# A change to a kernel

A Trainium2 kernel in Tile. Each change is traced through the code before it is run; then its result is given, and at the end why.

## The inputs

From the reference program:

~~~python
D_MODEL = 1024
BATCH = 1
SEQ = 256
DEPTH = 2
GRID_W = 64
CTX_LEN = 256
N_MIXERS = 2
S5_H = 16
S5_G = D_MODEL // S5_H
S5_P = 64
DT_MIN, DT_MAX = 1e-3, 1e-1
POOL_WINDOWS = (2, 4, 8, 16)
POOL_G = len(POOL_WINDOWS)
POOL_DG = D_MODEL // POOL_G
N_EXPERTS = 16
N_EXPERT_GROUPS = 4
EXPERTS_PER_GROUP = N_EXPERTS // N_EXPERT_GROUPS
TOP_K = 2
D_FF = 1024
N_S5_LAYERS = (DEPTH + 1) // 2
N_POOL_LAYERS = DEPTH // 2
DN_ALPHA = (2 * DEPTH) ** 0.25
DN_BETA = (8 * DEPTH) ** -0.25
LN_EPS = 1e-5
kernel_name = 'hybrid_s5_pool_moe_dit'
_drawn_inputs = setup_inputs
def setup_inputs(seed: int = 0) -> dict:
    key = jax.random.key(seed)
    ks = jax.random.split(key, 26)
    f32 = jnp.float32
    def nrm(k, shape, s):
        return jax.random.normal(k, shape, f32) * s
    D, G, P, H, E, F = D_MODEL, S5_G, S5_P, S5_H, N_EXPERTS, D_FF
    n_idx = jnp.arange(P, dtype=f32)
    return {
        'x': nrm(ks[0], (BATCH, SEQ, D), 1.0),
        'c': nrm(ks[1], (BATCH, D), 1.0),
        'ctx': nrm(ks[2], (BATCH, CTX_LEN, D), 1.0),
        'c_ctx': nrm(ks[3], (D,), 1.0),
        'mod_w': nrm(ks[4], (DEPTH, D, 6 * D), 0.5 * D ** -0.5),
        'mod_b': nrm(ks[5], (DEPTH, 6 * D), 0.02),
        'ln_g': 1.0 + nrm(ks[6], (DEPTH, 2, D), 0.02),
        'ln_b': nrm(ks[7], (DEPTH, 2, D), 0.02),
        's5_lam_re': -0.5 + nrm(ks[8], (N_S5_LAYERS, 2, G, P), 0.01),
        's5_lam_im': math.pi * n_idx + nrm(ks[9], (N_S5_LAYERS, 2, G, P), 0.01),
        's5_log_dt': jax.random.uniform(ks[10], (N_S5_LAYERS, 2, G), f32, math.log(DT_MIN), math.log(DT_MAX)),
        's5_b_re': nrm(ks[11], (N_S5_LAYERS, 2, G, P, H), (2 * H) ** -0.5),
        's5_b_im': nrm(ks[12], (N_S5_LAYERS, 2, G, P, H), (2 * H) ** -0.5),
        's5_c_re': nrm(ks[13], (N_S5_LAYERS, 2, G, H, P), P ** -0.5),
        's5_c_im': nrm(ks[14], (N_S5_LAYERS, 2, G, H, P), P ** -0.5),
        's5_d': nrm(ks[15], (N_S5_LAYERS, D), 1.0),
        's5_w_val': nrm(ks[16], (N_S5_LAYERS, D, D), DN_BETA * D ** -0.5),
        's5_w_gate': nrm(ks[17], (N_S5_LAYERS, D, D), D ** -0.5),
        'pool_w': nrm(ks[18], (N_POOL_LAYERS, POOL_G, POOL_DG, POOL_DG), DN_BETA * POOL_DG ** -0.5),
        'pool_scale': 1.0 + nrm(ks[19], (N_POOL_LAYERS, D), 0.02),
        'router_w': nrm(ks[20], (D, E), D ** -0.5),
        'router_b': nrm(ks[21], (E,), 0.01),
        'moe_w_gate': nrm(ks[22], (DEPTH, E, D, F), D ** -0.5),
        'moe_w_up': nrm(ks[23], (DEPTH, E, D, F), D ** -0.5),
        'moe_w_down': nrm(ks[24], (DEPTH, E, F, D), DN_BETA * F ** -0.5),
    }
def setup_inputs(seed=0):
    import zlib
    import numpy as np
    out = dict(_drawn_inputs(seed))
    spreads = {}
    factors = {'ctx': 64.0,
     'c_ctx': 64.0,
     'mod_b': 3.007,
     's5_lam_re': 64.0,
     's5_lam_im': 49.224,
     's5_log_dt': 64.0,
     's5_b_re': 64.0,
     's5_b_im': 64.0,
     's5_c_re': 64.0,
     's5_c_im': 64.0,
     's5_w_gate': 3.102,
     'pool_scale': 78.056,
     'router_b': 7.971}
    for name, (base, spread) in spreads.items():
        noise = np.random.default_rng([zlib.crc32(name.encode()), seed]).standard_normal(out[name].shape)
        drawn = base * np.exp(spread * noise) if base else spread * noise
        out[name] = __import__('jax').numpy.asarray(drawn.astype(out[name].dtype))
    for name, factor in factors.items():
        out[name] = (out[name] * factor).astype(out[name].dtype)
    return out
~~~

## The kernel

This version passes the check below. Parts that the changes do not touch are left out, as marked.

~~~python
import math
from contextlib import ExitStack, nullcontext
import numpy as np
import concourse.bass as bass
import concourse.tile as tile
from concourse import mybir
F32 = mybir.dt.float32
I32 = mybir.dt.int32
AF = mybir.ActivationFunctionType
OP = mybir.AluOpType
AX = mybir.AxisListType
PSUM = bass.MemoryType.PSUM
NE = 16
ALPHA = 4.0 ** 0.25
EPS = 1e-5
LAYER = 12 * NE
WINDOWS = (2, 4, 8, 16)
MOD_BUFS = 6
PLAN = ("z1 S5 W0 m W1 m t0 W2 m z0 t1 m l6 S6 t2 m l7 S7 W3 m x0 m r0 r1 r2 r3 g0 "
        "m r4 r5 r6 r7 g1 t3 m u0 x1 m r8 r9 m r10 r11 g2 r12 r13 m r14 r15 g3 u1")
SLOTS = 19
G1, A2, B2, G2, LG0, LB0, LG1, LB1 = range(8)
A1, B1 = 16, 17
CONST = (("ident", 128), ("tri", 128), ("ones", 128), ("iota", 64), ("jlt", 16),
         ("rowmask", 32), ("rowscale", 1), ("fold", 4),
         ("pickl", 131), ("pickc", 131), ("eye16", 16))
COFF = {}
# ... lines 28 to 31 left out
CW, CK = _o, COFF["pickl"][0]
def constants():
    p = np.arange(128)
    c = {}
    c["ident"] = np.eye(128)
    c["tri"] = p[:, None] < p[None, :]
    c["ones"] = np.ones((128, 128))
    c["iota"] = np.broadcast_to(np.arange(64), (128, 64))
    c["jlt"] = np.broadcast_to((np.arange(4)[None, :] < np.arange(4)[:, None]).reshape(16), (128, 16))
    h = p % 16
# ... lines 42 to 46 left out
    c["rowscale"] = np.where(np.isin(p % 32, [LG0, LB0, LG1, LB1, 8 + LG0, 8 + LB0]), ALPHA, 1.0).astype(np.float32)
    rows = [[A2, B2], [A1, B1], [8 + A2, 8 + B2]]
    c["fold"] = np.stack([np.isin(p % 32, t) for t in rows] + [p % 32 != 8 + G1], 1)
    out = np.concatenate([np.asarray(c[n], np.float32).reshape(128, w) for n, w in CONST], 1)
    return np.ascontiguousarray(out)
def pool_matrices():
    def box(n, k):
        t = np.arange(n)
        lo = np.clip(t - k // 2, 0, n)
        hi = np.clip(t + k - k // 2, 0, n)
        m = (t[None, :] >= lo[:, None]) & (t[None, :] < hi[:, None])
        return m / (hi - lo)[:, None]
# ... lines 59 to 65 left out
def layouts(a):
    o = {}
    A = lambda n: np.asarray(a[n])
    x, ctx = A("x")[0], A("ctx")[0]
    xr = x.reshape(32, 8, 64, 16)
    xu = np.concatenate([t[:, ::-1].transpose(1, 3, 2, 0) for t in (ctx.reshape(32, 8, 64, 16), xr)], 3).reshape(128, 8, 512)
    o["xr"] = x.reshape(32, 8, 1024).transpose(1, 0, 2).reshape(2, 128, 1024).transpose(1, 0, 2)
    o["cc"] = np.stack([A("c")[0].reshape(8, 128).T, A("c_ctx").reshape(8, 128).T], 1)
    par = lambda v: v.reshape(2, 2, 16, 2, 64).transpose(3, 4, 1, 0, 2).reshape(128, 64)
    ld = np.broadcast_to(A("s5_log_dt")[0][:, :, None], (2, 64, 64))
    o["lam"] = np.stack([par(A("s5_lam_re")[0]), par(A("s5_lam_im")[0]), par(ld)], 1)
    mat = lambda names, order: np.stack([A(n)[0].reshape(order[0]).transpose(order[1]) for n in names], 1)
    bb = mat(("s5_b_re", "s5_b_im"), ((2, 8, 4, 2, 64, 16), (3, 4, 1, 0, 2, 5))).reshape(2, 2, 64, 8, 128)
    cm = mat(("s5_c_re", "s5_c_im"), ((2, 8, 4, 2, 16, 64), (3, 5, 1, 0, 2, 4))).reshape(2, 2, 64, 8, 128)
    fl = lambda m: m.transpose(0, 2, 3, 1, 4).reshape(128, 8, 256)
    o["pk"] = np.concatenate([xu, fl(bb), fl(cm)], 2).transpose(1, 0, 2)
    o["dq"] = A("s5_d")[0].reshape(8, 128).T
    mw, mb = A("mod_w"), A("mod_b")
    mws, mbs = [], []
    for i in range(2):
        w = mw[i].reshape(8, 128, 6, 1024)
        b = mb[i].reshape(6, 1024)
        if i == 0:
            w, b = w.copy(), b.copy()
            w[:, :, :2] = w[:, :, :2].reshape(8, 128, 2, 64, 16).transpose(0, 1, 2, 4, 3).reshape(8, 128, 2, 1024)
            b[:2] = b[:2].reshape(2, 64, 16).transpose(0, 2, 1).reshape(2, 1024)
        mws.append(w.reshape(8, 128, 3, 2, 4, 256).transpose(2, 0, 1, 4, 3, 5).reshape(3, 8, 128, 2048))
        mbs.append(b.reshape(3, 2, 4, 256).transpose(0, 2, 1, 3).reshape(3, 4, 512))
    o["mw"] = np.stack(mws)
    o["mb"] = np.stack(mbs).reshape(24, 512)
    g, b = A("ln_g"), A("ln_b")
    v = np.zeros((4, 32, 256), np.float32)
    for i in range(2):
        for r, t in ((LG0, g[i, 0]), (LB0, b[i, 0]), (LG1, g[i, 1]), (LB1, b[i, 1])):
            v[:, 8 * i + r] = t.reshape(4, 256)
    for r, t in ((A2, g[0, 0]), (B2, b[0, 0]), (A1, g[0, 1]), (B1, b[0, 1]), (8 + A2, g[1, 0]), (8 + B2, b[1, 0]), (8 + G1, A("pool_scale")[0])):
        v[:, r] = t.reshape(4, 256)
    o["vec"] = v.reshape(128, 256)
    glu = lambda w: w.reshape(2, 8, 4, 16, 4, 256).transpose(4, 1, 3, 0, 2, 5).reshape(4, 128, 2048)
    o["glu"] = np.stack([glu(A("s5_w_gate")[0]), glu(A("s5_w_val")[0])])
    o["pw"] = A("pool_w")[0].reshape(8, 128, 256).transpose(1, 0, 2).reshape(128, 2, 1024)
    o["rw"] = A("router_w").reshape(8, 128, 16).transpose(1, 0, 2)
    o["rb"] = np.broadcast_to(A("router_b"), (128, 16))
    o["wg"], o["wu"], o["wd"] = A("moe_w_gate"), A("moe_w_up"), A("moe_w_down")
    o["cst"] = constants()
    o["qm"] = pool_matrices()
    return {k: np.ascontiguousarray(v) for k, v in o.items()}
class Kernel:
    def __init__(s, tc, d, out):
        s.tc, s.nc, s.d, s.out = tc, tc.nc, d, out
    def pool(s, name, bufs=1, **kw):
        return s.stack.enter_context(s.tc.tile_pool(name=name, bufs=bufs, **kw))
    def t2(s, name):
        return s.work.tile([128, 512], F32, tag="t2", name=name, bufs=13)
    def slab(s, name):
        s.nslab += 1
        return s.big.tile([128, 2, 1024], F32, tag=f"big{s.nslab % SLOTS}", name=name)
    def bank(s, tag="m"):
        return s.ps.tile([128, 512], F32, tag=tag, name="ps_" + tag, bufs=2 if tag == "m" else 1)
    def run(s):
        nc, tc = s.nc, s.tc
        with ExitStack() as s.stack:
            s.keep = s.pool("keep")
            s.ps = s.pool("ps", space=PSUM)
            s.small()
            with ExitStack() as st:
                s.mixer_s5(st)
            s.accp = s.pool("accp", space=PSUM)
            s.work = s.pool("work", reuse_waits="tile")
            s.big = s.pool("big", reuse_waits="tile")
            s.nslab = s.nload = 0
            s.W = []
# ... lines 138 to 143 left out
    def small(s):
        nc = s.nc
        s.cst = s.keep.tile([128, CK], F32, name="cst")
        s.C = {n: s.cst[:, a:b] for n, (a, b) in COFF.items() if b <= CK}
        s.vec = [s.keep.tile([128, 256], F32, name=f"vec{i}") for i in range(2)]
        s.cond = [s.keep.tile([128, 8, 32], F32, name=f"cond{i}") for i in range(2)]
        s.shift = s.keep.tile([128, 256], F32, name="shift")
        s.rw = s.keep.tile([128, 8, 16], F32, name="rw")
        s.rb = s.keep.tile([128, 16], F32, name="rb")
    def mod_setup(s):
        nc = s.nc
        for i, t in enumerate(s.cond):
            nc.scalar.activation(t[:, :, 0:16], s.cc[:, 0, :, None].to_broadcast([128, 8, 16]), AF.Silu)
            nc.scalar.activation(t[:, :, 16:32], s.cc[:, 1 - i, :, None].to_broadcast([128, 8, 16]), AF.Silu)
    def mod_step(s, i, p, k):
        nc = s.nc
        w = s.mod_tiles(s.d["mw"][i, p, k])
        def go(ps):
            for q in range(4):
                c = 4 * (3 * i + p) + q
                if k == 0:
                    nc.tensor.matmul(ps[32 * q:32 * q + 32], s.C["ident"][0:24, c:c + 1].to_broadcast([24, 32]), s.mb, start=True, stop=False, skip_group_check=True)
                last = nc.tensor.matmul(ps[32 * q:32 * q + 32], s.cond[i][:, k, :], w[q], start=False, stop=k == 7, skip_group_check=True)
            return last
        return go
    def mod_halves(s, src):
        w = []
        for h in range(2):
            t = s.mp.tile([128, 1024], F32, tag="mw", name="mw", bufs=MOD_BUFS)
            s.fetch(t, src[:, 1024 * h:1024 * h + 1024])
            w += [t[:, 0:512], t[:, 512:1024]]
        return w
    def mod_big(s, src):
        t = s.slab("mod").rearrange("p a b -> p (a b)")
        s.nc.sync.dma_start(t, src)
        return [t[:, 512 * q:512 * q + 512] for q in range(4)]
# ... lines 180 to 195 left out
    def fetch(s, dst, src):
        with s.behind(s.fetched):
            s.fetched = s.nc.sync.dma_start(dst, src)
    def behind(s, ins):
        return nullcontext() if ins is None else s.tc.issue_after(ins.ins)
    def mod_go(s, pe=None, act=None, n=1):
        for _ in range(n):
            try:
                s.mods.send((pe, act))
            except StopIteration:
                return
        return s.mod_last
    def mod_start(s):
        nc = s.nc
        nc.scalar.dma_start(s.vec[0], s.d["vec"])
        nc.scalar.dma_start(s.rw, s.d["rw"])
        nc.scalar.dma_start(s.rb, s.d["rb"])
        nc.gpsimd.tensor_scalar(s.vec[0], s.vec[0], s.C["rowscale"], None, op0=OP.mult)
        nc.gpsimd.tensor_copy(s.vec[1], s.vec[0])
    def mod_fold(s, i, p, ps, act):
        A, P = s.nc.scalar, s.nc.gpsimd
        vec, m, t = s.vec[i], [ps[:, 0:256], ps[:, 256:512]], s.mod_vec()
        with s.behind(act):
            def put(row, v):
                A.activation(t[:, 0], v, AF.Copy, scale=s.C["rowmask"][:, row:row + 1])
                return t[:, 0], OP.add
            def fold(v, j, bias=1.0):
                A.activation(t[:, 1], v, AF.Identity, scale=j, bias=bias)
                return t[:, 1], OP.mult
# ... lines 225 to 233 left out
    def spread(s, row, n, tag="m", ps=None):
        ps = s.bank(tag) if ps is None else ps
        for q in range(2):
            r = 32 * (2 * n + q) + row
            s.nc.tensor.matmul(ps[:, q * 256:(q + 1) * 256], s.C["ident"][:, r:r + 1].to_broadcast([128, 128]), s.vec[row >= 8], start=True, stop=True)
        return ps
    def columns(s, rows, name):
        n = len(rows)
        ps = s.bank("m")
        idt = s.C["ident"].rearrange("p (q r) -> p q r", r=32)
        for half in range(2):
            s.nc.tensor.matmul(ps[:, half * 4 * n:(half + 1) * 4 * n], s.vec[rows[0] >= 8][:, half * 128:(half + 1) * 128], idt[:, :, rows[0]:rows[0] + n], start=True, stop=True)
        t = s.work.tile([128, n, 8], F32, tag=name, name=name)
        s.nc.vector.tensor_copy(t.rearrange("p v (q h) -> p h q v", h=2), ps[:, 0:8 * n].rearrange("p (h q v) -> p h q v", h=2, q=4))
        return t
    def exp(s, T, out, x):
        v = s.nc.vector
        xc, t, r, q = T("e0"), T("e1"), T("e2"), T("e3")
        ti = s.tp.tile([128, 64], I32, tag="ei", name="ei")
# ... lines 253 to 270 left out
        rest, src = 2 * math.pi, x
# ... lines 272 to 278 left out
        def horner(o, cf):
            v.tensor_scalar(o, z, cf[0], None, op0=OP.mult)
            for c in cf[1:]:
                v.scalar_tensor_tensor(o, o, c, z, op0=OP.add, op1=OP.mult)
# ... lines 283 to 290 left out
    def mixer_s5(s, st):
        nc, tc, C = s.nc, s.tc, s.C
        v, P = nc.vector, nc.gpsimd
        p1, pe, pf, s.mp, pu = [st.enter_context(tc.tile_pool(name="s5" + n, bufs=1)) for n in "aefmu"]
        lam = p1.tile([128, 3, 64], F32, name="lam")
        s.fetched = nc.sync.dma_start(lam, s.d["lam"])
        s.cc = p1.tile([128, 2, 8], F32, name="cc")
        nc.scalar.dma_start(s.cc, s.d["cc"])
        S = p1.tile([128, 64, 2, 2, 2, 16], F32, name="S")
        dq = p1.tile([128, 8], F32, name="dq")
        coef = p1.tile([128, 5, 2, 2, 2, 32], F32, name="coef")
        dd = p1.tile([128, 8, 16], F32, name="dd")
        pw = pe.tile([128, 3, 9, 64], F32, name="pw")
        bz = pe.tile([128, 6, 2, 2, 4, 2, 16], F32, name="bz")
        nc.gpsimd.memset(bz, 0.0)
        sel = pe.tile([128, 2, 2, 64], F32, name="sel")
        U = pu.tile([128, 64, 64], F32, name="U")
        s.mod_setup()
        s.mod_tiles = s.mod_halves
        s.mod_vec = lambda: s.mp.tile([128, 2, 256], F32, tag="mv", name="mv")
        pr = ExitStack()
        pc = pr.enter_context(tc.tile_pool(name="s5r", bufs=1, side="right"))
        G = pc.tile([128, 3, 9, 64], F32, name="G")
        px = pr.enter_context(tc.tile_pool(name="s5x", space=PSUM, bufs=2))
        pd = st.enter_context(tc.tile_pool(name="s5d", bufs=1, space=bass.MemoryType.DRAM))
        st2 = ExitStack()
        p0 = st2.enter_context(tc.tile_pool(name="s5t", bufs=1, side="right"))
        s.tp = p0
        s.mb = p1.tile([24, 512], F32, name="mb")
        nc.scalar.dma_start(s.mb, s.d["mb"])
        nc.scalar.dma_start(s.cst, s.d["cst"][:, 0:CK])
        cst = pe.tile([128, CW - CK], F32, name="cst5")
        nc.scalar.dma_start(cst, s.d["cst"][:, CK:])
        C.update({n: cst[:, a - CK:b - CK] for n, (a, b) in COFF.items() if a >= CK})
        def part(ch):
            s.fetch(U[:, 8 * ch:8 * ch + 8].rearrange("p g c -> p (g c)"), s.d["pk"][ch][:, 0:512])
            t = pc.tile([128, 256], F32, tag="pb", name="pb", bufs=3)
            s.fetch(t, s.d["pk"][ch][:, 512:768])
            return t
        def second(ch):
            t = pe.tile([128, 256], F32, tag="pl", name="pl", bufs=5)
            s.fetch(t, s.d["pk"][ch][:, 768:1024])
            return t
# ... lines 334 to 342 left out
        T = lambda n: p0.tile([128, 64], F32, tag="t_" + n, name="t_" + n)
# ... lines 344 to 355 left out
        def big(tag, w):
            t = p0.tile([128, 9 * 64], F32, tag=tag, name=tag)
            return t[:, 0:w * 64].rearrange("p (a b) -> p a b", b=64)
        def cmul(orr, oi, a, b, w):
            x1, x2 = big("c0", w), big("c1", w)
            v.tensor_tensor(x1, a[0], b[0], OP.mult)
            v.tensor_tensor(x2, a[1], b[1], OP.mult)
            y1, y2 = big("c2", w), big("c3", w)
            v.tensor_tensor(y1, a[0], b[1], OP.mult)
            v.tensor_tensor(y2, a[1], b[0], OP.mult)
            v.tensor_tensor(orr, x1, x2, OP.subtract)
            v.tensor_tensor(oi, y1, y2, OP.add)
# ... lines 368 to 372 left out
        den, nr, fr, fi, t2 = T("den"), T("nr"), T("fr"), T("fi"), T("t2")
# ... lines 374 to 391 left out
        p2 = pr.enter_context(tc.tile_pool(name="s5b", bufs=1, side="right", reuse_waits="tile"))
        def factor(i, r, im):
            r, im = [x.rearrange("p (f c) -> p f c", f=2) for x in (r, im)]
            P.tensor_copy(coef[:, i, :, 0], r[:, :, None].to_broadcast([128, 2, 2, 32]))
            P.tensor_copy(coef[:, i, :, 1, 0], im)
            P.tensor_scalar(coef[:, i, :, 1, 1], im, -1.0, None, op0=OP.mult)
# ... lines 398 to 411 left out
        sh = [128, 4, 9, 16]
        sh2 = [128, 4, 8, 16]
        def cols(ch, d):
            c = 32 * (ch // 4) + 16 * d + 4 * (ch % 4)
            return slice(c, c + 4)
        def modulated(ch):
            uc = U[:, 8 * ch:8 * ch + 8, 0:32]
            v.tensor_tensor(uc, uc, sel[:, 0, 1, 8 * ch:8 * ch + 8, None].to_broadcast([128, 8, 32]), OP.mult)
            v.tensor_tensor(uc, uc, sel[:, 0, 0, 8 * ch:8 * ch + 8, None].to_broadcast([128, 8, 32]), OP.add)
            for g in range(8 * ch, 8 * ch + 8):
                nc.scalar.activation(U[:, g, 32:64], U[:, g, 32:64], AF.Identity, bias=sel[:, 1, 0, g:g + 1], scale=sel[:, 1, 1, g:g + 1])
        def states(hf):
            Sf = S.rearrange("p t f r d g -> p t f (r d g)")[:, :, hf]
            for i in range(5):
# ... lines 426 to 429 left out
                for a in range(0, n, 4):
                    m = min(n, 4)
                    tr = p1.tile([128, 4, 2, 64], F32, tag="tr", name="tr", bufs=2)[:, 0:m]
# ... lines 433 to 440 left out
            for t in range(31, 62):
                pq = p1.tile([128, 2, 2, 32], F32, tag=f"pq{hf}", name="pq")
# ... lines 443 to 449 left out
        def fill(ch):
            if ch > 4:
                next(scans[0])
        def added(ch, pk):
            hf, g0 = ch // 4, 4 * (ch % 4)
            bb = pk.rearrange("p (r d g h) -> p r d g h", r=2, d=2, g=4)
            x2 = pc.tile([128, 2, 2, 4, 16], F32, tag="xb", name="xb", bufs=2)
            v.tensor_tensor(x2[:, 0], bb[:, 0], bb[:, 1], OP.add)
            v.tensor_tensor(x2[:, 1], bb[:, 1], bb[:, 0], OP.subtract)
            for d in range(2):
                col = cols(ch, d)
                def gs(r):
                    a = G[:, r, :, col] if d == 0 else G[:, r, ::-1, col]
                    return a.rearrange("p s g -> p g s")[:, :, :, None].to_broadcast(sh)
                wide = lambda t: t[:, :, None, :].to_broadcast(sh)
                k1 = p2.tile(sh, F32, tag="k1", name="k1", bufs=2)
                w1 = p2.tile([128, 2] + sh[1:], F32, tag="w1", name="w1", bufs=2)
# ... lines 467 to 479 left out
                sp = px.tile([128, 512], F32, tag="sp", name="sp")
                for r in range(2):
                    tp = px.tile([128, 512], F32, tag="tp", name="tp") if r else s.bank("m")
                    for g in range(4):
                        nc.tensor.transpose(tp[:, g * 128:(g + 1) * 128], w1[:, r, g, 1 - d:9 - d].rearrange("p s h -> p (s h)"), C["ident"])
                    wt = p2.tile([128, 512], F32, tag="w1t", name="w1t", bufs=4)
# ... lines 486 to 501 left out
        def factors(ch, pk):
            cm = pk.rearrange("p (r d g h) -> p r d g h", r=2, d=2, g=4)
            x2 = pe.tile([128, 2, 2, 4, 16], F32, tag="xc", name="xc")
            P.tensor_tensor(x2[:, 0], cm[:, 0], cm[:, 1], OP.subtract)
            P.tensor_tensor(x2[:, 1], cm[:, 0], cm[:, 1], OP.add)
            if ch == 0:
                w = s.keep.tile([128, 2, 2] + sh2[1:], F32, tag="xh", name="w2_0")
            else:
                w = (pf if ch < 4 else pu if ch < 6 else p3).tile([128, 2, 2] + sh2[1:], F32, name=f"w2_{ch}")
            w2.append(w)
            for d in range(2):
                e = P
                col = cols(ch, d)
                def as_(r):
                    a = pw[:, r, 0:8, col] if d == 0 else pw[:, r, 7::-1, col]
                    return a.rearrange("p s g -> p g s")[:, :, :, None].to_broadcast(sh2)
                wide = lambda t: t[:, :, None, :].to_broadcast(sh2)
                k1 = pe.tile(sh2, F32, tag="q1", name="q1")
# ... lines 520 to 524 left out
        def lags(ch):
# ... lines 526 to 534 left out
                nc.tensor.matmul(kp[32 * g:32 * g + 32, 112:128], C["ident"][:, 32 * g:32 * g + 32], dd[:, ch], start=False, stop=True, skip_group_check=True)
            ka = pe.tile([128, 240], F32, tag="ka", name="ka", bufs=2)
            kas.append((nc.scalar.copy(ka, kp[:, 0:240]), ka))
            return last
        def spill(ch, act=None):
            dst = kd[ch // 2][ch % 2]
            if act is None:
                s.fetch(dst, kas[ch][1])
            else:
                with s.behind(act):
                    nc.scalar.dma_start(dst, kas[ch][1])
        def windows(qt):
            t = p3.tile([128, 16, 128], F32, tag="tz", name="tz", bufs=2)
            for i in range(8):
                s.fetch(t[16 * i:16 * i + 16], kd[qt][:, :, 16 * i:16 * i + 128].rearrange("c (g h) x -> h (c g) x", h=16))
            tz.append(t)
        def within(qt):
            for g in range(16):
                q, mq = g % 4, 4 * qt + g // 4
                last = nc.tensor.matmul(y[qt][32 * q:32 * q + 32, (mq % 4) * 128:(mq % 4 + 1) * 128], U[:, 16 * qt + g, 32:64], tz[qt][:, g], start=mq % 4 == 0, stop=False, skip_group_check=True)
            return last
        tz, kas = [], []
        kd = [pd.tile([2, 128, 240], F32, name=f"kd{qt}") for qt in range(4)]
        modulated(0)
        for ch in range(8):
# ... lines 560 to 572 left out
            if ch < 5:
                if ch == 0:
                    a8 = [pw[:, 0, 8], pw[:, 1, 8]]
                else:
                    sq = p1.tile([128, 8, 64], F32, tag="tr", name="sq", bufs=2)
# ... lines 578 to 585 left out
        yp = st.enter_context(tc.tile_pool(name="s5y", bufs=1, space=PSUM))
        y = [yp.tile([128, 512], F32, name=f"y{i}") for i in range(4)]
        p3 = st.enter_context(tc.tile_pool(name="s5c", bufs=1, side="right", reuse_waits="tile"))
        X = [S.rearrange("p t f r d g -> p (t f r d g)")[:, 0:2048].rearrange("p (m k) -> p m k", k=32), U[:, :, 0:32]]
        def cleared(d):
            for g2 in range(2):
                rows = slice(64 * g2, 64 * g2 + 64)
                x = X[d][rows, 32 - 32 * g2:64 - 32 * g2].rearrange("p m (a b) -> p m a b", a=2)
                act = nc.scalar.copy(x, bz[rows, 0, 0, 0, 0, 1 - g2][:, None, None].to_broadcast([64, 32, 2, 16]))
            return act
        def collected(hf, d, t0, t1, e):
            for g2 in range(2):
                rows = slice(64 * g2, 64 * g2 + 64)
                x = X[d][rows, 32 * g2:32 * g2 + 32].rearrange("p c (r g) -> p c r g", r=2)
                x = (x[:, ::-1] if d else x)[:, t0:t1]
                ins = (nc.scalar.copy if e else v.tensor_copy)(x, S[rows, 31 + t0:31 + t1, hf, :, d])
            return ins
        def readout(mq):
            for d in range(2):
                for r in range(2):
                    for h in range(2):
                        gp = 2 * mq + h
                        k = 16 * r + gp % 16
                        last = nc.tensor.matmul(y[mq // 4][64 * h:64 * h + 64, (mq % 4) * 128:(mq % 4 + 1) * 128], X[d][:, :, k],
                                                w2[gp // 4][:, d, r, gp % 4].rearrange("p s h -> p (s h)"), start=False, stop=d == 1 and r == 1, skip_group_check=True)
            return last
        def gelu(b):
            return nc.scalar.activation(yg[:, :, 4 * b:4 * b + 4].rearrange("p j m h -> p m j h"), y[b].rearrange("p (m j h) -> p m j h", m=4, j=8), AF.Gelu_apprx_tanh)
        def turned(hf):
            for q in range(4):
                rows = slice(32 * q, 32 * q + 32)
                p = s.bank("m")[:, 0:256]
                for j in range(8):
                    nc.tensor.transpose(p[:, 32 * j:32 * j + 32], yg[rows, j, 8 * hf:8 * hf + 8].rearrange("p m h -> p (m h)"), C["ident"][rows, 32 * q:32 * q + 32])
                (nc.scalar.copy if q % 2 else v.tensor_copy)(s.yT[:, 4 * hf + q], p)
# ... lines 621 to 627 left out
        yg = p3.tile([128, 8, 16, 16], F32, tag="tz", name="yg", bufs=2)
        s.yT = s.keep.tile([128, 8, 256], F32, tag="xh", name="yT")
# ... lines 630 to 649 left out
    def glu(s):
# ... lines 651 to 658 left out
        for tb in range(2):
# ... lines 660 to 668 left out
        for tb in range(2):
# ... lines 670 to 685 left out
        with s.behind(act):
            nc.scalar.activation(s.work.tile([1, 1], F32, tag="rs0", name="rs")[0:1], s.C["ones"][0:1, 0:1], AF.Sqrt)
# ... lines 688 to 690 left out
    def gauge(s, tb, after=None):
        nc, work, v = s.nc, s.work, s.nc.vector
        st = work.tile([128, 2, 6], F32, tag=f"st{tb}", name="st")
        mv = work.tile([128, 2], F32, tag=f"mv{tb}", name="mv")
        rs = work.tile([128, 1], F32, tag=f"rs{tb}", name="rs")
# ... lines 696 to 703 left out
    def norm(s):
        nc, work, v = s.nc, s.work, s.nc.vector
        s.xh = s.keep.tile([128, 2, 1024], F32, tag="xh", name="xh")
        nm = work.tile([128, 1], F32, tag="nm", name="nm")
        m, rs = s.gauge(0)
        v.scalar_tensor_tensor(nm, m, -1.0, rs, op0=OP.mult, op1=OP.mult)
        for n in range(2):
            cols = slice(n * 512, (n + 1) * 512)
            nc.scalar.activation(s.xh[:, 0, cols], s.part(0, n), AF.Identity, bias=nm, scale=rs)
        m, rs = s.gauge(1)
        for n in range(2):
            cols = slice(n * 512, (n + 1) * 512)
            v.tensor_scalar(s.xh[:, 1, cols], s.part(1, n), m, rs, op0=OP.subtract, op1=OP.mult)
    def scales(s, row):
        return [s.spread(row, n, t) for n, t in enumerate("gu")]
    def quarters(s):
        s.acc = [[s.accp.tile([128, 512], F32, tag=f"acc{tb}{n}", name="acc") for n in range(2)] for tb in range(2)]
        s.part = lambda tb, n: s.acc[tb][n]
    def accumulate(s, row):
        s.quarters()
        for tb in range(2):
            for q in range(4):
                r = 32 * q + row
                s.nc.tensor.matmul(s.acc[tb][q // 2][:, (q % 2) * 256:(q % 2 + 1) * 256], s.C["ident"][:, r:r + 1].to_broadcast([128, 128]), s.vec[row >= 8], start=q % 2 == 0, stop=False, skip_group_check=True)
    def residual(s, row):
        for n in range(2):
            a = s.spread(row, n)
            for tb in range(2):
                x = s.t2("x")
                s.nc.vector.tensor_tensor(x, s.xh[:, tb, n * 512:(n + 1) * 512], a, OP.mult)
                s.nc.tensor.matmul(s.acc[tb][n], s.C["ident"], x, start=False, stop=False, skip_group_check=True)
    def finish_prepare(s):
        t = s.slab("fab")
        s.fab = [t[:, i, n * 512:(n + 1) * 512] for i in range(2) for n in range(2)]
        for i, row in enumerate((LG1, LB1)):
            for n, ps in enumerate(s.scales(8 + row)):
                s.nc.scalar.copy(s.fab[2 * i + n], ps)
    def finish(s):
        nc, v, P = s.nc, s.nc.vector, s.nc.gpsimd
        a, b = s.fab[:2], s.fab[2:]
        o = s.out.rearrange("(c b j) d -> b j c d", b=2, j=4)
        out = s.keep.tile([128, 2, 1024], F32, tag="xh", name="out")
        cols = [slice(n * 512, (n + 1) * 512) for n in range(2)]
        g0 = s.gauge(0)
        nm = s.work.tile([128, 1], F32, tag="nm", name="nm")
# ... lines 749 to 760 left out
        for tb, n in ((0, 0), (1, 0), (0, 1), (1, 1)):
# ... lines 762 to 794 left out
        for tb in range(2):
# ... lines 796 to 801 left out
    def load(s, upto):
        while s.nload < min(upto, 2 * LAYER + 2):
            n = s.nload
            s.nload += 1
            t = s.slab(f"w{n}")
            s.W.append(t)
            if n == LAYER:
                src = s.d["qm"]
            elif n == LAYER + 1:
                src = s.d["pw"]
            else:
                i, n = (0, n) if n < LAYER else (1, n - LAYER - 2)
                e, k, q = n // 12, n // 4 % 3, n % 4
                src = s.d[("wg", "wu", "wd")[k]][i, e, 256 * q:256 * q + 256].rearrange("(k p) n -> p k n", p=128)
            if s.nload == 2 * LAYER + 2:
                s.nc.sync.dma_start(t[:, 0], src[:, 0])
                t, src = t[:, 1], src[:, 1]
            s.loaded = s.nc.sync.dma_start(t, src)
    def prepare(s, i):
        nc, work = s.nc, s.work
        v = nc.vector
        ab = s.columns([8 * i + A2, 8 * i + B2], f"ab{i}")
        s.AB[i] = ab
        s.rwa = work.tile([128, 9, 16], F32, tag="rwa", name="rwa")
        v.memset(s.rwa[:, 8], 0.0)
        v.tensor_tensor(s.rwa[:, 0:8], s.rw, ab[:, 0, :, None].to_broadcast([128, 8, 16]), OP.mult)
        ps = s.bank("m")
        for k in range(8):
            nc.tensor.matmul(ps[:, 0:16], ab[:, 1, k:k + 1].to_broadcast([128, 128]), s.rw[:, k, :], start=k == 0, stop=k == 7)
        s.rba = work.tile([128, 16], F32, tag="rba", name="rba")
        v.tensor_tensor(s.rba, ps[:, 0:16], s.rb, OP.add)
    def gains(s, i):
        nc, work = s.nc, s.work
        ps = s.bank("m")
        for q in range(4):
            r = 32 * q + 8 * i + G2
            nc.tensor.matmul(ps[64 * (q // 2):64 * (q // 2) + 64, (q % 2) * 256:(q % 2 + 1) * 256], s.C["ident"][:, r:r + 1].to_broadcast([128, 64]), s.vec[i], start=True, stop=True, skip_group_check=True)
        s.gain = work.tile([128, 512], F32, tag="gain", name="gain")
        nc.scalar.copy(s.gain, ps)
        ps = s.bank("m")
        for q in range(4):
            r = 32 * q + 8 * i + G2
            nc.tensor.matmul(ps[32 * q:32 * q + 32, 0:256], s.C["ident"][:, r:r + 1].to_broadcast([128, 32]), s.vec[i], start=True, stop=True, skip_group_check=True)
        s.gain4 = work.tile([128, 256], F32, tag="gain4", name="gain4")
        nc.scalar.copy(s.gain4, ps[:, 0:256])
    def route(s, shift):
        nc, work, C = s.nc, s.work, s.C
        hT = []
        for k in range(8):
            if k % 2 == 0:
                p = s.bank("mmgu"[k // 2])
            for tb in range(2):
                last = nc.tensor.transpose(p[:, (k % 2) * 256 + tb * 128:][:, :128], s.xh[:, tb, k * 128:(k + 1) * 128], C["ident"])
            if k % 2 == 1:
                t = s.t2("hT")
                (nc.vector.tensor_copy if k % 4 == 1 else nc.scalar.copy)(t, p)
                hT.append(t.rearrange("p (k t) -> p k t", k=2))
        lq = s.bank("m")[:, 0:256]
        s.mod_go(last, None, 2)
        for k in range(8):
            q = 32 * (k % 4)
            nc.tensor.matmul(lq[q:q + 32], s.rwa[:, k:k + 2].rearrange("p a b -> p (a b)"), hT[k // 2][:, k % 2], start=k < 4, stop=k >= 4, skip_group_check=True)
        lt = s.t2("lt")[:, 0:256]
        nc.vector.tensor_copy(lt, lq)
        lp = s.bank("m")
        for tb in range(2):
            last = nc.tensor.matmul(lp[:, tb * 16:tb * 16 + 16], lt[:, tb * 128:(tb + 1) * 128], C["rowmask"][:, 0:16], start=True, stop=True)
        with s.behind(last):
            s.accumulate(shift)
        s.mod_go(last, None, 4)
        T = lambda n, shape: work.tile([128] + shape, F32, tag="r_" + n, name="r_" + n)
        v = nc.vector
        l = T("l", [2, 16])
        v.tensor_tensor(l, lp[:, 0:32].rearrange("p (a b) -> p a b", a=2), s.rba[:, None, :].to_broadcast([128, 2, 16]), OP.add)
        mx = T("mx", [2])
        v.tensor_reduce(mx, l, axis=AX.X, op=OP.max)
        v.tensor_tensor(l, l, mx[:, :, None].to_broadcast([128, 2, 16]), OP.subtract)
        ex = T("ex", [2, 16])
        nc.scalar.activation(ex, l, AF.Exp)
# ... lines 881 to 885 left out
        def rank(x, n, nm):
            a = x[:, :, None, :].to_broadcast([128, n, 4, 4])
            b = x[:, :, :, None].to_broadcast([128, n, 4, 4])
            t = work.tile([128, 256], F32, tag="aTb", name="rank")[:, 0:32 * n]
            gt, eq = [t[:, 16 * n * j:16 * n * j + 16 * n].rearrange("p (a i j) -> p a i j", i=4, j=4) for j in range(2)]
            v.tensor_tensor(gt, a, b, OP.is_gt)
            v.tensor_tensor(eq, a, b, OP.is_equal)
            v.tensor_tensor(eq, eq, C["jlt"].rearrange("p (i j) -> p i j", i=4)[:, None].to_broadcast([128, n, 4, 4]), OP.mult)
            v.tensor_tensor(gt, gt, eq, OP.add)
            c = T("c" + nm, [n, 4])
            v.tensor_reduce(c, gt, axis=AX.X, op=OP.add)
            return c
# ... lines 898 to 908 left out
        M = T("M", [8, 4])
        v.tensor_tensor(M, m, bb, OP.mult)
        M2 = M.rearrange("p (a g) b -> p a (g b)", a=2)
        rp = s.bank("m")
        nc.tensor.matmul(rp[:, 0:16], C["tri"], M2[:, 0], start=True, stop=True)
        nc.tensor.matmul(rp[:, 16:32], C["ones"], M2[:, 0], start=True, stop=False)
        nc.tensor.matmul(rp[:, 16:32], C["tri"], M2[:, 1], start=False, stop=True)
        nc.tensor.matmul(rp[:, 32:48], C["ones"], M2[:, 0], start=True, stop=False)
        nc.tensor.matmul(rp[:, 32:48], C["ones"], M2[:, 1], start=False, stop=True)
        s.rm = T("rm", [2, 16])
        v.scalar_tensor_tensor(s.rm.rearrange("p a b -> p (a b)"), rp[:, 0:32], 1.0, M.rearrange("p a b -> p (a b)"), op0=OP.add, op1=OP.mult)
        v.tensor_scalar(s.rm, s.rm, 1.0, None, op0=OP.subtract)
        s.cnt = work.tile([1, 16], I32, tag="cnt", name="cnt")
        v.tensor_copy(s.cnt, rp[0:1, 32:48])
        v.tensor_tensor(ws, ws, bb, OP.mult)
        den = T("den", [2])
# ... lines 925 to 928 left out
    def dispatch(s, p):
        nc, work, C, v = s.nc, s.work, s.C, s.nc.vector
        sh = [128, 2, 2, 64]
        P = work.tile(sh, F32, tag="P", name="P", bufs=2)
        PW = work.tile(sh, F32, tag="PW", name="PW", bufs=2)
        pick = lambda t: t[:, :, 2 * p:2 * p + 2, None].to_broadcast(sh)
        v.tensor_tensor(P, C["iota"][:, None, None, :].to_broadcast(sh), pick(s.rm), OP.is_equal)
        v.tensor_tensor(PW, P, pick(s.Wt), OP.mult)
        XT = []
        for h in range(2):
            xp = s.bank("m").rearrange("p (k t) -> p k t", k=4)
            for k in range(4):
                for tb in range(2):
                    nc.tensor.matmul(xp[:, k], s.xh[:, tb, (4 * h + k) * 128:(4 * h + k + 1) * 128], P[:, tb].rearrange("p e t -> p (e t)"), start=tb == 0, stop=tb == 1)
            t = s.t2("XT").rearrange("p (k t) -> p k t", k=4)
            col = lambda r: s.ab[:, r, 4 * h:4 * h + 4, None].to_broadcast([128, 4, 128])
            v.tensor_tensor(t, xp, col(0), OP.mult)
            v.tensor_tensor(t, t, col(1), OP.add)
            XT.append(t)
        return XT, PW
    def back(s, PW):
        nc = s.nc
        pp = s.bank("m")
        for tb in range(2):
            nc.tensor.transpose(pp[:, tb * 128:(tb + 1) * 128], PW[:, tb].rearrange("p e t -> p (e t)"), s.C["ident"])
        PT = s.work.tile([128, 256], F32, tag="PT", name="PT", bufs=2)
        nc.scalar.copy(PT, pp[:, 0:256])
        return PT
    def product(s, X, w, tag, m):
        g = s.bank(tag)
        c = 8 * m
        for k in range(8):
            for n in range(128 // m):
                s.nc.tensor.matmul(g[m * n:m * n + m, 0:c], X(k), w[k // 2][:, k % 2, n * c:(n + 1) * c], start=k == 0, stop=k == 7)
        return g[:, 0:c]
    def gated(s, X, w, m):
        g = s.product(X, w[0], "g", m)
        sg = s.t2("sg")[:, 0:8 * m]
        s.nc.scalar.activation(sg, g, AF.Silu)
        u = s.product(X, w[1], "u", m)
        a = s.t2("a")[:, 0:8 * m]
        s.nc.vector.tensor_tensor(a, sg, u, OP.mult)
        return a
    def parts(s, t, m):
        n = m // 16
        return lambda k: t[:, (k % n) * 128 + (k // n) * m:(k % n) * 128 + (k // n) * m + m]
    def turn(s, a, m, t=None):
        nc = s.nc
        n = m // 16
        p = s.bank("m")
        for j in range(n):
            nc.tensor.transpose(p[:, j * 128:(j + 1) * 128], a[:, j * 128:(j + 1) * 128], s.C["ident"])
        t = s.t2("aT")[:, 0:8 * m] if t is None else t
        nc.scalar.copy(t, p[:, 0:8 * m])
        return s.parts(t, m)
    def scatter(s, PT, ys, stop):
        for tb in range(2):
            for n in range(2):
                s.nc.tensor.matmul(s.acc[tb][n], PT[:, tb * 128:(tb + 1) * 128], ys[n], start=False, stop=stop, skip_group_check=True)
    def more(s, e, w, base):
        nc, work, C, v = s.nc, s.work, s.C, s.nc.vector
        rm = work.tile([128, 2, 1], F32, tag="rmb", name="rmb")
        v.tensor_scalar(rm, s.rm[:, :, e:e + 1], base, None, op0=OP.subtract)
        sh = [128, 2, 32]
        P = work.tile(sh, F32, tag="Pb", name="Pb")
        PW = work.tile(sh, F32, tag="PWb", name="PWb")
        v.tensor_tensor(P, C["iota"][:, None, 0:32].to_broadcast(sh), rm.to_broadcast(sh), OP.is_equal)
        v.tensor_tensor(PW, P, s.Wt[:, :, e:e + 1].to_broadcast(sh), OP.mult)
        xp = s.bank("m")[:, 0:256].rearrange("p (k t) -> p k t", k=8)
        for k in range(8):
            for tb in range(2):
                nc.tensor.matmul(xp[:, k], s.xh[:, tb, k * 128:(k + 1) * 128], P[:, tb], start=tb == 0, stop=tb == 1)
        XT = s.t2("XTb")[:, 0:256].rearrange("p (k t) -> p k t", k=8)
        v.tensor_tensor(XT, xp, s.ab[:, 0, :, None].to_broadcast([128, 8, 32]), OP.mult)
        v.tensor_tensor(XT, XT, s.ab[:, 1, :, None].to_broadcast([128, 8, 32]), OP.add)
        pp = s.bank("m")
        for tb in range(2):
            nc.tensor.transpose(pp[0:32, tb * 128:(tb + 1) * 128], PW[:, tb], C["ident"])
        nc.scalar.copy(s.PTb, pp[0:32, 0:256])
        return s.gated(lambda k: XT[:, k], w, 32)
    def put(s, X, w):
        y = s.product(X, w, "m", 32)
        ys = [s.t2("ysb")[0:32] for n in range(2)]
        for q in range(4):
            rows = slice(32 * q, 32 * q + 32)
            s.nc.vector.tensor_tensor(ys[q // 2][:, (q % 2) * 256:(q % 2 + 1) * 256], y[rows], s.gain4[rows], OP.mult)
        s.scatter(s.PTb, ys, False)
    def overflow(s, e, w):
        tc, nc = s.tc, s.nc
        with s.behind(s.loaded):
            cnt = nc.values_load(s.cnt[0:1, e:e + 1], min_val=0, max_val=256)
        s.PTb = s.work.tile([32, 256], F32, tag="PTb", name="PTb")
        s.aTb = s.work.tile([128, 256], F32, tag="aTb", name="aTb")
        with tc.If(cnt > 64):
            with tc.If(cnt > 96):
                nc.vector.memset(s.base, 96.0)
                with tc.For_i(0, (cnt - 65) // 32, 1):
                    s.put(s.turn(s.more(e, w, s.base), 32), w[2])
                    nc.vector.tensor_scalar(s.base, s.base, 32.0, None, op0=OP.add)
            s.turn(s.more(e, w, 64.0), 32, s.aTb)
        return cnt
    def rest(s, cnt, w):
        with s.tc.If(cnt > 64):
            s.put(s.parts(s.aTb, 32), w[2])
    def moe(s, i):
        if i == 0:
            s.prepare(i)
        s.ab = s.AB[i]
        s.norm()
        s.route(8 * i + LB0)
        s.base = s.work.tile([128, 1], F32, tag="base", name="base")
        nxt = s.dispatch(0)
        s.gains(i)
        pend = None
        for p in range(NE // 2):
            XT, PW = nxt
            ys = [s.t2("ys") for n in range(2)]
            for h in range(2):
                e = 2 * p + h
                n = i * (LAYER + 2) + 12 * e
                s.load(n + SLOTS)
                w = [s.W[n + 4 * k:n + 4 * k + 4] for k in range(3)]
                if h == 0 and pend:
                    s.scatter(*pend, False)
                cnt = s.overflow(e, w)
                a = s.gated(lambda k: XT[k // 4][:, k % 4, 64 * h:64 * h + 64], w, 64)
                if e == 5:
                    s.residual(8 * i + LG0)
                if e == 7 and i == 0:
                    s.prepare(1)
                    s.pc = s.columns([A1], "pc")
                if h == 1 and p < NE // 2 - 1:
                    nxt = s.dispatch(p + 1)
                t = s.turn(a, 64)
                if h == 0:
                    PT = s.back(PW)
                if i and e == NE - 2:
                    s.finish_prepare()
                y = s.product(t, w[2], "m", 64)
                for m in range(2):
                    s.nc.vector.tensor_tensor(ys[m][64 * h:64 * h + 64], y[64 * m:64 * m + 64], s.gain[64 * m:64 * m + 64], OP.mult)
                s.rest(cnt, w)
            pend = (PT, ys)
        s.scatter(*pend, True)
        if i == 0:
            s.load(LAYER + SLOTS)
def kernel(**inputs):
    import concourse.bacc as bacc
    from concourse.bass_utils import run_bass_kernel_spmd
    nc = bacc.Bacc("TRN2", target_bir_lowering=False, num_devices=1)
    arr = layouts(inputs)
    d = {k: nc.dram_tensor("in_" + k, v.shape, F32, kind="ExternalInput").ap() for k, v in arr.items()}
    out = nc.dram_tensor("out0", (256, 1024), F32, kind="ExternalOutput").ap()
    with tile.TileContext(nc) as tc:
        Kernel(tc, d, out).run()
    r = run_bass_kernel_spmd(nc, [{"in_" + k: v for k, v in arr.items()}], core_ids=[0])
    return r.results[0]["out0"].reshape(1, 256, 1024)
~~~

## The check

Each version is built for the chip and then run in the instruction-level simulator with its race detector on. The run must end, and the outputs must be finite and agree with the reference within bounds. A version can fail by a data race, a semaphore race, a deadlock, NaN or inf, wrong values, a read of memory that it has not written, or a refusal by the build. The simulator fills memory that was never written with NaN and refuses most reads of bytes that still belong to an earlier tile. Tile gives a tile its slot at its first write; tiles of one tag take their slots in the order in which the code first writes them, while other ready work may be reordered; a deadlock over slots is found when the kernel is built.

## Change 1, to the kernel above

~~~diff
--- before.py
+++ after.py
@@ -18,6 +18,7 @@
 MOD_BUFS = 6
 PLAN = ("z1 S5 W0 m W1 m t0 W2 m z0 t1 m l6 S6 t2 m l7 S7 W3 m x0 m r0 r1 r2 r3 g0 "
         "m r4 r5 r6 r7 g1 t3 m u0 x1 m r8 r9 m r10 r11 g2 r12 r13 m r14 r15 g3 u1")
+BRANCH = (mybir.EngineType.PE, mybir.EngineType.Activation, mybir.EngineType.DVE)
 SLOTS = 19
 G1, A2, B2, G2, LG0, LB0, LG1, LB1 = range(8)
 A1, B1 = 16, 17
@@ -985,58 +986,50 @@
         for tb in range(2):
             for n in range(2):
                 s.nc.tensor.matmul(s.acc[tb][n], PT[:, tb * 128:(tb + 1) * 128], ys[n], start=False, stop=stop, skip_group_check=True)
-    def more(s, e, w, base):
+    def more(s, e, w, base, m):
         nc, work, C, v = s.nc, s.work, s.C, s.nc.vector
         rm = work.tile([128, 2, 1], F32, tag="rmb", name="rmb")
-        v.tensor_scalar(rm, s.rm[:, :, e:e + 1], base, None, op0=OP.subtract)
-        sh = [128, 2, 32]
-        P = work.tile(sh, F32, tag="Pb", name="Pb")
-        PW = work.tile(sh, F32, tag="PWb", name="PWb")
-        v.tensor_tensor(P, C["iota"][:, None, 0:32].to_broadcast(sh), rm.to_broadcast(sh), OP.is_equal)
+        v.tensor_scalar(rm, s.rm[:, :, e:e + 1], float(base), None, op0=OP.subtract)
+        sh = [128, 2, m]
+        P = work.tile([128, 2, 64], F32, tag="Pb", name="Pb")[:, :, 0:m]
+        PW = work.tile([128, 2, 64], F32, tag="PWb", name="PWb")[:, :, 0:m]
+        v.tensor_tensor(P, C["iota"][:, None, 0:m].to_broadcast(sh), rm.to_broadcast(sh), OP.is_equal)
         v.tensor_tensor(PW, P, s.Wt[:, :, e:e + 1].to_broadcast(sh), OP.mult)
-        xp = s.bank("m")[:, 0:256].rearrange("p (k t) -> p k t", k=8)
+        xp = s.bank("m")[:, 0:8 * m].rearrange("p (k t) -> p k t", k=8)
         for k in range(8):
             for tb in range(2):
                 nc.tensor.matmul(xp[:, k], s.xh[:, tb, k * 128:(k + 1) * 128], P[:, tb], start=tb == 0, stop=tb == 1)
-        XT = s.t2("XTb")[:, 0:256].rearrange("p (k t) -> p k t", k=8)
-        v.tensor_tensor(XT, xp, s.ab[:, 0, :, None].to_broadcast([128, 8, 32]), OP.mult)
-        v.tensor_tensor(XT, XT, s.ab[:, 1, :, None].to_broadcast([128, 8, 32]), OP.add)
+        XT = s.t2("XTb")[:, 0:8 * m].rearrange("p (k t) -> p k t", k=8)
+        v.tensor_tensor(XT, xp, s.ab[:, 0, :, None].to_broadcast([128, 8, m]), OP.mult)
+        v.tensor_tensor(XT, XT, s.ab[:, 1, :, None].to_broadcast([128, 8, m]), OP.add)
         pp = s.bank("m")
         for tb in range(2):
-            nc.tensor.transpose(pp[0:32, tb * 128:(tb + 1) * 128], PW[:, tb], C["ident"])
-        nc.scalar.copy(s.PTb, pp[0:32, 0:256])
-        return s.gated(lambda k: XT[:, k], w, 32)
-    def put(s, X, w):
-        y = s.product(X, w, "m", 32)
-        ys = [s.t2("ysb")[0:32] for n in range(2)]
-        for q in range(4):
-            rows = slice(32 * q, 32 * q + 32)
-            s.nc.vector.tensor_tensor(ys[q // 2][:, (q % 2) * 256:(q % 2 + 1) * 256], y[rows], s.gain4[rows], OP.mult)
-        s.scatter(s.PTb, ys, False)
-    def overflow(s, e, w):
-        tc, nc = s.tc, s.nc
-        with s.behind(s.loaded):
-            cnt = nc.values_load(s.cnt[0:1, e:e + 1], min_val=0, max_val=256)
-        s.PTb = s.work.tile([32, 256], F32, tag="PTb", name="PTb")
-        s.aTb = s.work.tile([128, 256], F32, tag="aTb", name="aTb")
-        with tc.If(cnt > 64):
-            with tc.If(cnt > 96):
-                nc.vector.memset(s.base, 96.0)
-                with tc.For_i(0, (cnt - 65) // 32, 1):
-                    s.put(s.turn(s.more(e, w, s.base), 32), w[2])
-                    nc.vector.tensor_scalar(s.base, s.base, 32.0, None, op0=OP.add)
-            s.turn(s.more(e, w, 64.0), 32, s.aTb)
-        return cnt
-    def rest(s, cnt, w):
-        with s.tc.If(cnt > 64):
-            s.put(s.parts(s.aTb, 32), w[2])
+            nc.tensor.transpose(pp[0:m, tb * 128:(tb + 1) * 128], PW[:, tb], C["ident"])
+        PT = s.t2("PTb")[0:m, 0:256]
+        nc.scalar.copy(PT, pp[0:m, 0:256])
+        a = s.gated(lambda k: XT[:, k], w, m)
+        y = s.product(s.turn(a, m), w[2], "m", m)
+        ys = [s.t2("ysb")[0:m] for n in range(2)]
+        gain = s.gain if m == 64 else s.gain4
+        for q in range(128 // m):
+            rows, c = slice(m * q, m * q + m), 8 * m * q
+            v.tensor_tensor(ys[c // 512][:, c % 512:c % 512 + 8 * m], y[rows], gain[rows], OP.mult)
+        s.scatter(PT, ys, False)
+    def overflow(s, cnt, e, w):
+        with s.tc.If(cnt > 64, preferred_fallthrough_block=False):
+            s.more(e, w, 64, 32)
+            with s.tc.If(cnt > 96, preferred_fallthrough_block=False):
+                s.more(e, w, 96, 32)
+                with s.tc.If(cnt > 128, preferred_fallthrough_block=False):
+                    s.more(e, w, 128, 64)
+                    s.more(e, w, 192, 64)
     def moe(s, i):
         if i == 0:
             s.prepare(i)
+        nc = s.nc
         s.ab = s.AB[i]
         s.norm()
         s.route(8 * i + LB0)
-        s.base = s.work.tile([128, 1], F32, tag="base", name="base")
         nxt = s.dispatch(0)
         s.gains(i)
         pend = None
@@ -1048,10 +1041,11 @@
                 n = i * (LAYER + 2) + 12 * e
                 s.load(n + SLOTS)
                 w = [s.W[n + 4 * k:n + 4 * k + 4] for k in range(3)]
+                cnt = nc.values_load(s.cnt[0:1, e:e + 1], engines=BRANCH, min_val=0, max_val=256)
                 if h == 0 and pend:
                     s.scatter(*pend, False)
-                cnt = s.overflow(e, w)
                 a = s.gated(lambda k: XT[k // 4][:, k % 4, 64 * h:64 * h + 64], w, 64)
+                s.overflow(cnt, e, w)
                 if e == 5:
                     s.residual(8 * i + LG0)
                 if e == 7 and i == 0:
@@ -1067,7 +1061,6 @@
                 y = s.product(t, w[2], "m", 64)
                 for m in range(2):
                     s.nc.vector.tensor_tensor(ys[m][64 * h:64 * h + 64], y[64 * m:64 * m + 64], s.gain[64 * m:64 * m + 64], OP.mult)
-                s.rest(cnt, w)
             pend = (PT, ys)
         s.scatter(*pend, True)
         if i == 0:
~~~

### Trace

1. The hunks in order.
 - `BRANCH` names three engine types: PE, Activation, DVE.
 - `more(e, w, base, m)` takes a constant base and a width m, and now also does the turn, the third product, the gain and the scatter. Its tags are rmb, Pb, PWb, t2 and the PSUM tags m, g, u.
 - `Pb` and `PWb` become [128, 2, 64], sliced to m. `PTb` becomes a t2 tile.
 - `put`, `rest`, the loop, `s.base`, `s.PTb` and `s.aTb` are removed.
 - `overflow` becomes three nested Ifs with four calls of `more`.
 - `moe` loads the count on `BRANCH` before the pending scatter, and runs `overflow` after the main `gated`.

2. Are all ranks covered once? `s.rm` is (position + 1) * M - 1, so a chosen token has its rank and an unchosen one has -1. The main pass compares with iota 0..63. The calls take (64,32): ranks 64..95; (96,32): 96..127; (128,64): 128..191; (192,64): 192..255. For an unchosen token -1 - 64 = -65, which never equals an iota value. A count of 65 enters only the first If, 97 the second and 129 the third; 128 leaves rank 127 to the second call. A count of 256 ends at rank 255. No rank is lost or doubled. For a count of 140 the fourth call picks nothing: P is zero, XT equals the bias column, and PT is zero, so its scatter adds finite times zero.

3. Shapes at m = 64. P is [128, 2, 64] and `iota` has 64 columns. `xp = s.bank("m")[:, 0:512]` split by k=8 gives 64 columns per k, exactly one bank. The transpose writes `pp[0:64, 128*tb : +128]`. In `product`, c = 512 and n takes 0 and 1, so the outputs are rows 0..63 and 64..127 by 512 columns. This is the shape of the main path.
 `turn(a, 64)` makes four transposes, and `parts` with n = 4 gives `[(k%4)*128 + (k//4)*64 : +64]`. For k = 7 that is columns 448..511, in range.
 The gain loop runs q = 0, 1 with c = 0, 512: `ys[0][:, 0:512]` and `ys[1][:, 0:512]` against `s.gain[rows]`, whose upper 64 rows hold quarters 2 and 3 as `gains` writes them.

4. Shapes at m = 32. `Pb[:, :, 0:32]` has a row step of 64, and `P[:, tb]` is 32 contiguous columns. `xp` covers 256 columns. `product` has c = 256 and four row groups of 32. The gain loop has c = 0, 256, 512, 768, giving ys[0] low, ys[0] high, ys[1] low, ys[1] high, against `gain4` rows 32q. Each ys half [32, 512] is filled before `scatter` reads it. PT rows 0..31 and ys rows 0..31 agree in contraction length and start partition.

5. Operand legality. In the gain multiply, y is in PSUM and gain in SBUF, so only one input comes from PSUM; the Trainium skill's PSUM page warns that a second PSUM tensor input would read as zeros, and there is none here. The output starts at partition 0 while the inputs start at 32q, but only one input is in SBUF, so the two-SBUF-input quadrant hazard does not arise. `tensor_scalar` now takes `float(base)`, an fp32 immediate. `gated` multiplies sg (SBUF, row 0) by u (PSUM). All are legal.

6. Can the t2 tag, 13 slots, run out inside an If? Each `more` first writes XTb, PTb, sg, a, aT, ysb, ysb: seven tiles. At h = 0, two XT tiles still have a reader at h = 1, and the main a waits for `turn`; the pending ys have their scatter earlier in the code. That is 3 + 7 = 10. At h = 1 the main gated has already read XT, so ys (2) and a (1) stay: 3 + 7 = 10. Even with XT still counted it is 12. Four calls write 28 tiles, but each call's tiles have their last reader inside that call, before the next call needs their slots. A strict ring of 13 would have tripped over the long-lived XT; the language allots from freed slots, and the order of first writes is that of the code. The residual's x tiles and the next dispatch come after `overflow`. No cycle.

7. PSUM. The accumulators hold four banks, m two, g and u one each: eight. At `overflow` the main g and u have had their Silu and multiply traced, so the inner `s.bank("g")` and `s.bank("u")` wait on earlier work, not later. xp, pp, turn's p and y each have their readers directly behind them inside the call. The order closes.

8. Accumulation bits. The inner scatters use start=False, stop=False on `s.acc`. `accumulate` opened each bank with start at q % 2 == 0 and wrote all 512 columns over 128 partitions in `route`. The Trainium skill says that a matmul without the first flag adds where the bit is set; every element therefore adds. The inner products use start=True in m, g and u banks only, whose row groups of 32 or 64 are whole quadrants, so clearing one group leaves the others' bits alone.

9. Who uses the register? `values_load(..., engines=BRANCH)` loads the count on PE, Activation and DVE. Inside the Ifs stand `nc.tensor`, `nc.scalar` and `nc.vector` only: no DMA, no gpsimd, no sync. Every engine that must branch has the value. `s.cnt` is written in `route` by `tensor_copy` before the first load, and layer 1's write comes after layer 0's reads, tracked by tile. Dropping `behind(s.loaded)` removes a queue-order edge on the sync queue; sync no longer loads the count, and nothing read there depended on it. How the builder treats `preferred_fallthrough_block` is not printed.

10. Removed names. `s.base`, `s.PTb` and `s.aTb` have no printed reader left; the tag aTb remains in `rank`, which makes its own tile. Weights: w[0..2] are slabs loaded before both uses, and w[2] still has its main product after the If, so its slab is not released early; w[0] and w[1] get their last readers in the If, and `s.load` for later slabs follows in code. Space: Pb and PWb grow by 256 bytes each per partition, while PTb loses 1024 and base goes, so the total shrinks.

11. Parts of `route` and `run` are left out and nothing is inferred from them. No certain fault was met. The riskiest access is the main a tile held across four nested `more` calls in the shared t2 tag; 3 + 7 live tiles against `bufs=13` closes it. What remains is the builder's handling of an If over three engines, where the body's engines match `BRANCH`. The forecast is a pass.

Verdict before the run: it passes the check (chance of passing: 80 in 100).

### Result

The version deadlocked.

~~~text
DeadlockException: Deadlock detected!
Tile acc_13073 (needed by I-13079, InstMatmult from kernel.py::239) is waiting for a slot of tag 'acc10' of pool 'accp' (bufs=1); all of that tag's slots are held by acc_2903.
Tile acc_13074 (needed by I-13085, InstMatmult from kernel.py::239) is waiting for a slot of tag 'acc11' of pool 'accp' (bufs=1); all of that tag's slots are held by acc_2904.
Tile PW_5435 (needed by I-5437, InstTensorTensor from kernel.py::937) is waiting for a slot of tag 'PW' (without tag= or offset=, a tile's tag is its name) of pool 'work' (bufs=2); all of that tag's slots are held by PW_2985, PW_4190.
Tile P_6697 (needed by I-6699, InstTensorTensor from kernel.py::936) is waiting for a slot of tag 'P' (without tag= or offset=, a tile's tag is its name) of pool 'work' (bufs=2); all of that tag's slots are held by P_4189, P_5434.
Tile XTb_3102 (needed by I-3078, BassTileConditionalBlock from kernel.py::1019) is waiting for a slot of tag 't2' of pool 'work' (bufs=13); only 3 of that tag's slots are held (by XT_2997, XT_3009, a_3076), but this control-flow block can't start until as many are free as its body uses.
Tile w19_3612 (needed by I-3613, InstDMACopy from kernel.py::820) is waiting for a slot of tag 'big17' of pool 'big' (bufs=1); all of that tag's slots are held by w0_2769.
Tile w20_3614 (needed by I-3615, InstDMACopy from kernel.py::820) is waiting for a slot of tag 'big18' of pool 'big' (bufs=1); all of that tag's slots are held by w1_2771.
Tile w21_3616 (needed by I-3617, InstDMACopy from kernel.py::820) is waiting for a slot of tag 'big0' of pool 'big' (bufs=1); all of that tag's slots are held by w2_2773.
Tile w22_3618 (needed by I-3619, InstDMACopy from kernel.py::820) is waiting for a slot of tag 'big1' of pool 'big' (bufs=1); all of that tag's slots are held by w3_2775.
[cut]
~~~

## Trying a fix

The root line is XTb_3102: the conditional block of line 1019 waits until as many t2 slots are free as its body uses. Three are held, by XT_2997, XT_3009 and a_3076. Their readers stand behind `s.overflow(cnt, e, w)`: the h = 1 `gated` and the `turn` of a. So at most 10 of 13 slots can be free. Step 6 counted seven live tiles per call, but four `more` calls declare 28 tiles, and the message shows that the block asks for more than ten at its start. The four-call body brought this about; the old body wrote nine. The acc, P, PW and weight-slab lines are later work queued behind the block; the list is cut. A repair can bound the body's t2 demand at ten. One set of seven tiles, rewritten by all four calls, does it without more SBUF and leaves `bufs=13` alone.

~~~diff
--- before.py
+++ after.py
@@ -963,10 +963,9 @@
                 s.nc.tensor.matmul(g[m * n:m * n + m, 0:c], X(k), w[k // 2][:, k % 2, n * c:(n + 1) * c], start=k == 0, stop=k == 7)
         return g[:, 0:c]
-    def gated(s, X, w, m):
+    def gated(s, X, w, m, t=None):
         g = s.product(X, w[0], "g", m)
-        sg = s.t2("sg")[:, 0:8 * m]
+        sg, a = [x[:, 0:8 * m] for x in t or (s.t2("sg"), s.t2("a"))]
         s.nc.scalar.activation(sg, g, AF.Silu)
         u = s.product(X, w[1], "u", m)
-        a = s.t2("a")[:, 0:8 * m]
         s.nc.vector.tensor_tensor(a, sg, u, OP.mult)
         return a
@@ -987,5 +986,5 @@
             for n in range(2):
                 s.nc.tensor.matmul(s.acc[tb][n], PT[:, tb * 128:(tb + 1) * 128], ys[n], start=False, stop=stop, skip_group_check=True)
-    def more(s, e, w, base, m):
+    def more(s, e, w, base, m, t):
         nc, work, C, v = s.nc, s.work, s.C, s.nc.vector
         rm = work.tile([128, 2, 1], F32, tag="rmb", name="rmb")
@@ -1000,5 +999,5 @@
             for tb in range(2):
                 nc.tensor.matmul(xp[:, k], s.xh[:, tb, k * 128:(k + 1) * 128], P[:, tb], start=tb == 0, stop=tb == 1)
-        XT = s.t2("XTb")[:, 0:8 * m].rearrange("p (k t) -> p k t", k=8)
+        XT = t[0][:, 0:8 * m].rearrange("p (k t) -> p k t", k=8)
         v.tensor_tensor(XT, xp, s.ab[:, 0, :, None].to_broadcast([128, 8, m]), OP.mult)
         v.tensor_tensor(XT, XT, s.ab[:, 1, :, None].to_broadcast([128, 8, m]), OP.add)
@@ -1006,9 +1005,9 @@
         for tb in range(2):
             nc.tensor.transpose(pp[0:m, tb * 128:(tb + 1) * 128], PW[:, tb], C["ident"])
-        PT = s.t2("PTb")[0:m, 0:256]
+        PT = t[1][0:m, 0:256]
         nc.scalar.copy(PT, pp[0:m, 0:256])
-        a = s.gated(lambda k: XT[:, k], w, m)
-        y = s.product(s.turn(a, m), w[2], "m", m)
-        ys = [s.t2("ysb")[0:m] for n in range(2)]
+        a = s.gated(lambda k: XT[:, k], w, m, t[2:4])
+        y = s.product(s.turn(a, m, t[4][:, 0:8 * m]), w[2], "m", m)
+        ys = [x[0:m] for x in t[5:7]]
         gain = s.gain if m == 64 else s.gain4
         for q in range(128 // m):
@@ -1017,11 +1016,12 @@
         s.scatter(PT, ys, False)
     def overflow(s, cnt, e, w):
+        t = [s.t2(n) for n in ("XTb", "PTb", "sgb", "ab", "aTb", "ysb", "ysb")]
         with s.tc.If(cnt > 64, preferred_fallthrough_block=False):
-            s.more(e, w, 64, 32)
+            s.more(e, w, 64, 32, t)
             with s.tc.If(cnt > 96, preferred_fallthrough_block=False):
-                s.more(e, w, 96, 32)
+                s.more(e, w, 96, 32, t)
                 with s.tc.If(cnt > 128, preferred_fallthrough_block=False):
-                    s.more(e, w, 128, 64)
-                    s.more(e, w, 192, 64)
+                    s.more(e, w, 128, 64, t)
+                    s.more(e, w, 192, 64, t)
     def moe(s, i):
         if i == 0:
~~~

The block now writes seven t2 tiles, all first written by the outermost call. With two XT and one a at h = 0, or two ys and one a at h = 1, that makes 10 of 13. Each rewrite waits for the previous call's readers, which Tile tracks, and every slice is written before it is read. SBUF does not grow. The risk left is a fault that the deadlock hid, such as a race around the nested blocks, or an unprinted line. Chance of passing: 77 in 100.

The patched version passed the check.

The run confirms that seven t2 tiles shared by the four calls let the block start, and it showed no second fault; the patched version was not run on a chip. The patch cures the fault for the check. It keeps the three nested Ifs and the widths of 32 and 64. Each rewrite now waits for the previous call's readers of that tile. No printed line shows the same slip elsewhere.

## Why change 1 failed

The rule is in the message: a control-flow block "can't start until as many are free as its body uses". Slots that one call would hand to the next inside the body do not lower that need below what was free. The exact need is not printed; it is likely all 13, the total of 28 capped at `bufs`. The tag `rmb`, with four tiles in the body and one slot, passes in the patched version, which suits that reading.

The starting kernel was protected by its smaller body. Its block made 9 t2 tiles and ran before the main `gated`. It met at most two XT and two ys, at h = 1, with 9 slots free. Its place did not protect it: behind the main `gated` three slots are held and 10 are free, so a body of nine would fit there too.

On a chip. The build stops while the instructions are being ordered, so no program exists and nothing reaches a chip.

The trace in hindsight. Step 6 went wrong. It counted 28 tiles, then closed with "each call's tiles have their last reader inside that call, before the next call needs their slots". That assumes that slots recycled call by call inside an If lower what the block needs at its start. So "3 + 7 live tiles" was the wrong sum for separate tiles; it became the right one only when the patched version made the seven tiles common to all calls. The held tiles were counted correctly, but were never set against the whole body.

The printed code gave the warning: the old body made six tiles in the loop and three after it, which just fitted the 9 free slots. The change enlarged the body to 28 tiles.

Step 11 repeats the error. Step 10's space count stands: the tag `aTb` keeps its slot, since `rank` makes a [128, 256] tile of it.

To carry over. When work inside a Tile If grows or the block moves, count all tiles of each shared tag that its body first writes, over all its calls. Set that count, or the tag's `bufs` where that is smaller, against the slots free at its start while longer-lived tiles of that tag are held. The cap at `bufs` is the likely reading given above. Tiles read after the block cannot be counted on to free their slots for it.
